# A change to a kernel

A Trainium2 kernel in Tile. Each change is traced through the code before it is run; then its result is given, and at the end why.

## The inputs

From the reference program:

~~~python
D_MODEL = 1024
BATCH = 1
SEQ = 512
DEPTH = 2
GRID_W = 64
N_MEM = 256
HEAD_DIM = 64
NA_HEADS = 6
NA_KH = 8
NA_KW = 16
DIL_PAIRS = ((128, 1), (512, 4), (2048, 16))
DIL_HEADS_PER_GROUP = 2
DIL_HEADS = 6
MEM_HEADS = 4
D_A = 384
D_B = 384
D_B_OUT = 128
D_M = 256
N_BRANCH = 3
D_IN = 3 * D_A + 3 * D_B + D_M + N_BRANCH * D_MODEL
D_FF = 2816
CONV_W = 3
Q_BLOCK = 128
RMS_EPS = 1e-6
NEG_INF = -1e30
kernel_name = 'hybrid_na_dilated_mem_encoder'
_drawn_inputs = setup_inputs
def setup_inputs(seed: int = 0) -> dict:
    key = jax.random.key(seed)
    ks = jax.random.split(key, 20)
    f32 = jnp.float32
    def nrm(k, shape, scale):
        return jax.random.normal(k, shape, f32) * scale
    def gain(k, shape):
        return 1.0 + 0.05 * jax.random.normal(k, shape, f32)
    return {
        'x': nrm(ks[0], (BATCH, SEQ, D_MODEL), 1.0),
        'mem': nrm(ks[1], (BATCH, N_MEM, D_MODEL), 1.0),
        'mem_norm_g': gain(ks[2], (D_MODEL,)),
        'g_pre_mix': gain(ks[3], (DEPTH, D_MODEL)),
        'w_in': nrm(ks[4], (DEPTH, D_MODEL, D_IN), D_MODEL ** -0.5),
        'rpb_na': nrm(ks[5], (DEPTH, NA_HEADS, 2 * NA_KH - 1, 2 * NA_KW - 1), 0.5),
        'w_mem_kv': nrm(ks[6], (DEPTH, D_MODEL, 2 * D_M), D_MODEL ** -0.5),
        'b_gate': nrm(ks[7], (DEPTH, N_BRANCH, D_MODEL), 0.1),
        'w_br_a': nrm(ks[8], (DEPTH, D_A, D_MODEL), D_A ** -0.5),
        'w_br_b': nrm(ks[9], (DEPTH, D_B_OUT, D_MODEL), D_B_OUT ** -0.5),
        'w_br_m': nrm(ks[10], (DEPTH, D_M, D_MODEL), D_M ** -0.5),
        'w_out': nrm(ks[11], (DEPTH, D_MODEL, D_MODEL), D_MODEL ** -0.5),
        'g_post_mix': gain(ks[12], (DEPTH, D_MODEL)),
        'g_pre_ffn': gain(ks[13], (DEPTH, D_MODEL)),
        'w_up': nrm(ks[14], (DEPTH, D_MODEL, 2 * D_FF), D_MODEL ** -0.5),
        'conv_w': nrm(ks[15], (DEPTH, CONV_W, 2 * D_FF), CONV_W ** -0.5),
        'conv_b': nrm(ks[16], (DEPTH, 2 * D_FF), 0.02),
        'w_down': nrm(ks[17], (DEPTH, D_FF, D_MODEL), D_FF ** -0.5),
        'g_post_ffn': gain(ks[18], (DEPTH, D_MODEL)),
    }
def setup_inputs(seed=0):
    import zlib
    import numpy as np
    out = dict(_drawn_inputs(seed))
    spreads = {}
    factors = {}
    for name, (base, spread) in spreads.items():
        noise = np.random.default_rng([zlib.crc32(name.encode()), seed]).standard_normal(out[name].shape)
        drawn = base * np.exp(spread * noise) if base else spread * noise
        out[name] = __import__('jax').numpy.asarray(drawn.astype(out[name].dtype))
    for name, factor in factors.items():
        out[name] = (out[name] * factor).astype(out[name].dtype)
    return out
~~~

## The kernel

This version passes the check below.

~~~python
import heapq
import concourse.bass as bass
import concourse.tile as tile
from concourse import mybir
from concourse._compat import with_exitstack
F32 = mybir.dt.float32
F32R = mybir.dt.float32r
AF = mybir.ActivationFunctionType
ALU = mybir.AluOpType
AX = mybir.AxisListType
D_MODEL = 1024
SEQ = 512
GRID_W = 64
N_MEM = 256
NA_HEADS = 6
MEM_HEADS = 4
D_FF = 2816
KD = D_MODEL // 128
NIN = 44
NFF = D_FF // 128
RMS_EPS = 1e-6
BIG = 1e30
HALVES = (slice(0, 256), slice(256, 512))
FULL = slice(0, 512)
FIRST = (0, 3, 6, 1, 4, 7)
ORDER = mybir.DependencyInfo(mybir.DependencyClass.NoSync, mybir.DependencyReason.DATA)
V_PRE, V_POST, V_PREF, V_POSTF, V_BG, V_CW, V_CB = 0, 8, 16, 24, 32, 56, 188
V_N = 232
LAT_QK, LAT_SM, LAT_T, LAT_V, LAT_T2 = 1.0, 4.5, 1.5, 2.0, 0.6
STEP_A, STEP_B, STEP_M = 9.0, 9.0, 5.5
SQG, LOG, GEN, KVE = {0: (), 1: ()}, {0: (), 1: ()}, 'GGVGVG', 'VVGG'
SD1 = 4.0
MARGIN = 0.3
SB = True
TAILG = (0, 2, 4, 6)
KVD, GWD, NG, LAT1 = 7.3, 1.0, 2, 12.0
class Woven:
    def __init__(self, tc):
        self.tc, self.nc = tc, tc.nc
        self.clk, self.seq = 0.0, 0
        self.jobs, self.waiting, self.flags = [], [], set()
        self.prev, self.busy = None, False
    def pe(self, inst, cost):
        ins = inst.ins
        if self.prev is not None:
            self.tc.add_manual_dep(ins, self.prev.name, ORDER, reason="issue order")
        self.prev = ins
        self.clk += cost
    def spawn(self, gen, delay=0.0):
        self.seq += 1
        heapq.heappush(self.jobs, (self.clk + delay, self.seq, gen))
    def _step(self):
        due, _, gen = heapq.heappop(self.jobs)
        self.clk = max(self.clk, due)
        self.busy = True
        got = next(gen, None)
        self.busy = False
        if got is None:
            return
        if isinstance(got, str):
            if got in self.flags:
                self.spawn(gen)
            else:
                self.waiting.append((got, gen))
        else:
            self.spawn(gen, got)
    def tick(self):
        while not self.busy and self.jobs and self.jobs[0][0] <= self.clk:
            self._step()
    def give(self, flag):
        self.flags.add(flag)
        for f, gen in [w for w in self.waiting if w[0] == flag]:
            self.spawn(gen)
        self.waiting = [w for w in self.waiting if w[0] != flag]
    def need(self, *flags):
        for f in flags:
            while f not in self.flags:
                self._step()
class Counted:
    def __init__(self, engine, wv, fixed, rate):
        self.engine, self.wv, self.fixed, self.rate, self.t = engine, wv, fixed, rate, 0.0
    def __getattr__(self, name):
        op = getattr(self.engine, name)
        def issue(*args, **kw):
            out = kw["out"] if "out" in kw else args[0]
            n = 1
            for d in out.shape[1:]:
                n *= d
            self.t = max(self.t, self.wv.clk) + self.fixed + n * self.rate
            return op(*args, **kw)
        return issue
@with_exitstack
def tile_hybrid_encoder(ctx, tc, xT, memT, memg, vecs, rpb, w_in, w_kv, w_bra, w_brb, w_brm,
                        w_out, w_up, w_down, c_ident, c_mask, c_tab0, c_tab1, out):
    nc = tc.nc
    depth = w_in.shape[0]
    const = ctx.enter_context(tc.tile_pool(name="const", bufs=1))
    wp = ctx.enter_context(tc.tile_pool(name="wp", bufs=3))
    mp = ctx.enter_context(tc.tile_pool(name="mp", bufs=32))
    hp = ctx.enter_context(tc.tile_pool(name="hp", bufs=16))
    tp = ctx.enter_context(tc.tile_pool(name="tp", bufs=2))
    sp = ctx.enter_context(tc.tile_pool(name="sp", bufs=12))
    ps_mm = ctx.enter_context(tc.tile_pool(name="ps_mm", bufs=3, space=bass.MemoryType.PSUM))
    ps_s = ctx.enter_context(tc.tile_pool(name="ps_s", bufs=2, space=bass.MemoryType.PSUM))
    ps_t = ctx.enter_context(tc.tile_pool(name="ps_t", bufs=2, space=bass.MemoryType.PSUM))
    ps_o = ctx.enter_context(tc.tile_pool(name="ps_o", bufs=1, space=bass.MemoryType.PSUM))
    uid, last_copy, last_act, crit, last_lo = [0], [None], [None], [None], {}
    wv = Woven(tc)
    def nm(s):
        uid[0] += 1
        return f"{s}_{uid[0]}"
    def big(dt=F32R, shape=(128, 512)):
        return mp.tile(list(shape), dt, tag="m", name=nm("m"))
    def htile(dt=F32R, shape=(128, 512)):
        return hp.tile(list(shape), dt, tag="h", name=nm("h"))
    def ktile(dt=F32R, shape=(128, 512)):
        return tp.tile(list(shape), dt, tag="ka", name=nm("ka"), bufs=12)
    def ytile(shape=(128, 512)):
        return tp.tile(list(shape), F32, tag="y", name=nm("y"), bufs=8)
    def small(tag, bufs, shape=(128, 256)):
        return tp.tile(list(shape), F32, tag=tag, name=nm(tag), bufs=bufs)
    def smalls(n=2):
        return sp.tile([128, n], F32, tag="st", name=nm("st"))
    def mmbank(shape=(128, 512)):
        return ps_mm.tile(list(shape), F32, tag="mm", name=nm("mm"))
    def sbank(shape=(128, 512)):
        return ps_s.tile(list(shape), F32, tag="s", name=nm("s"))
    def tbank(shape=(128, 512)):
        return ps_t.tile(list(shape), F32, tag="pt", name=nm("pt"))
    def obank(p=64):
        return ps_o.tile([p, 512], F32, tag="o", name=nm("o"))
    def f32(ap):
        return ap.bitcast(F32)
    G = nc.gpsimd
    ACT, V = Counted(nc.scalar, wv, 0.1, 0.8e-3), Counted(nc.vector, wv, 0.065, 1.05e-3)
    DUP, MDUP = G, G
    MSQ = G
    def ready(least):
        return max(least, max(ACT.t, V.t) - wv.clk + MARGIN)
    xs = [const.tile([128, 4, 512], F32, name=f"x{i}") for i in range(2)]
    x = [xs[k // 4][:, k % 4, :] for k in range(KD)]
    def load_x(half):
        for k in range(0, KD, 2):
            nc.sync.dma_start(out=xs[k // 4][:, k % 4:k % 4 + 2, half], in_=xT[:, k:k + 2, half])
    load_x(HALVES[0])
    eps = const.tile([128, 1], F32, name="eps")
    nc.gpsimd.memset(eps, RMS_EPS)
    ACT.activation(smalls(1), eps, AF.Sqrt)
    mean = const.tile([128, 1], F32, name="mean")
    nc.gpsimd.memset(mean, 1.0 / D_MODEL)
    zero = const.tile([128, 8], F32, name="zero")
    nc.gpsimd.memset(zero, 0.0)
    ident = const.tile([128, 128], F32, name="ident")
    nc.gpsimd.dma_start(out=ident, in_=c_ident)
    vec = const.tile([128, depth, V_N], F32, name="vec")
    nc.gpsimd.dma_start(out=vec, in_=vecs)
    mg = const.tile([128, KD], F32, name="mg")
    nc.gpsimd.dma_start(out=mg, in_=memg)
    mask = const.tile([128, 3, 256], F32, name="mask")
    tab0 = const.tile([128, 2, 515], F32, name="tab0")
    tab1 = const.tile([128, 2, 256], F32, name="tab1")
    def behind(ins, other):
        if other is not None and ins is not other:
            tc.add_manual_dep(ins, other.name, ORDER, reason="issue order")
    def split(src, hi, lo, eng=None):
        last_copy[0] = ACT.copy(hi, src).ins
        last_lo[eng or V] = (eng or V).tensor_sub(lo, src, f32(hi)).ins
    def weights(src, K, C, slot=None, eng=None, after=None):
        raw = wp.tile([128, K, C], F32, tag="wraw", name=nm("wraw"))
        nc.sync.dma_start(out=raw, in_=src)
        if slot is None:
            hi = wp.tile([128, K, C], F32R, tag="whi", name=nm("whi"), bufs=2)
            lo = wp.tile([128, K, C], F32R, tag="wlo", name=nm("wlo"), bufs=2)
            split(raw, hi, lo, eng)
            behind(last_copy[0], after)
            return [(hi[:, k, :], lo[:, k, :]) for k in range(K)]
        n = 512 // C
        w = []
        for k in range(0, K, n):
            c = min(n, K - k)
            hi, lo = slot(F32R, (128, c, C)), slot(F32R, (128, c, C))
            split(raw[:, k:k + c, :], hi, lo, eng)
            w += [(hi[:, i, :], lo[:, i, :]) for i in range(c)]
        return w
    def mm(ps, a, b, first, last, cost):
        wv.pe(nc.tensor.matmul(ps, a, b, start=first, stop=last), cost)
    def mm3(ps, a, b, first, last, n=512):
        (ah, al), (bh, bl) = a, b
        cost = max(n, 256) / 2400.0
        mm(ps, ah, bh, first, False, cost)
        mm(ps, ah, bl, False, False, cost)
        mm(ps, al, bh, False, last, cost)
    def transposes(ps, srcs):
        for i, s in enumerate(srcs):
            wv.pe(nc.tensor.transpose(ps[:, 128 * i:128 * i + 128], s, ident), 0.11)
    def linear(ps, w, rhs, cols=FULL, c0=0, k0=0, total=None):
        n = len(w)
        total = total or n
        for k in range(n):
            mm3(ps, [t[:, c0:c0 + 128] for t in w[k]], [t[:, cols] for t in rhs[k0 + k]],
                k0 + k == 0, k0 + k == total - 1, cols.stop - cols.start)
            wv.tick()
    def mm_stacked(ps, q, kh, kl, n):
        cost = n / 2400.0
        mm(ps, q, kh, True, False, cost)
        mm(ps, q, kl, False, True, cost)
    def part(hi, lo, src, scale):
        if scale is None:
            split(src, hi, lo)
        else:
            ACT.activation(hi, src, AF.Copy, scale=scale)
            V.scalar_tensor_tensor(out=lo, in0=src, scalar=scale, in1=f32(hi), op0=ALU.mult, op1=ALU.subtract)
    def stack_split(ps, tiles, scale=None, pv=lambda t: t, tv=lambda t: t):
        for t, row in zip(tiles, (0, 64)):
            part(tv(t[row:row + 64]), tv(t[64 - row:128 - row]), pv(ps[row:row + 64]), scale)
    def twice_split(ps, his, los, scale=None, eng=None):
        for hi, lo, row in zip(his, los, (0, 64)):
            own, other = slice(row, row + 64), slice(64 - row, 128 - row)
            part(hi[own], lo[own], ps[own], scale)
            eng.tensor_copy(hi[other], hi[own])
            eng.tensor_copy(lo[other], lo[own])
    def mm1(ps, a, b, first, last, n):
        mm(ps, a, b, first, last, 4 * n / 2400.0)
    def transpose_copy(srcs):
        ps = tbank()
        transposes(ps, srcs)
        t = big(F32)
        ACT.copy(t, ps)
        return t
    def transpose_split(srcs, slot=big):
        ps = tbank()
        transposes(ps, srcs)
        hi, lo = slot(), slot()
        split(ps, hi, lo)
        return hi, lo
    def sumsq_add(acc, src, first, slot=None, eng=None):
        if first:
            ACT.activation(acc, src, AF.Square)
        else:
            n = acc.shape[-1]
            sq = slot((128, 256)) if slot else small("sq2", 4) if n == 256 else small("sq", 1, (128, 512))
            ACT.activation(sq, src, AF.Square)
            (eng or V).tensor_add(acc, acc, sq)
    def acctile():
        return small("acc", 2, (128, 512))
    def rstd_job(accs, n, box):
        nb = n // 128
        bank = tbank((128, n + nb))
        pr, pt = bank[:, 0:n], bank[:, n:n + nb]
        for i, a in enumerate(accs):
            for b in range(nb):
                mm(pt[:, b:b + 1], a[:, 128 * b:128 * b + 128], mean, i == 0 and b == 0,
                   i == len(accs) - 1 and b == nb - 1, 0.11)
        rs = smalls(nb)
        crit[0] = ACT.activation(rs, pt, AF.Sqrt, bias=eps, scale=1.0).ins
        V.reciprocal(rs, rs)
        yield 0.8
        for b in range(nb):
            one = rs[:, b:b + 1]
            spread = bass.AP(one.tensor, one.offset, [list(one.ap[0]), [0, 128]])
            mm(pr[:, 128 * b:128 * b + 128], spread, ident, True, True, 0.22)
        box.append(pr)
    def normed(src, g, rs, hi, lo, eng=None):
        h32 = small("h32", 3)
        V.scalar_tensor_tensor(out=h32, in0=src, scalar=g, in1=rs, op0=ALU.mult, op1=ALU.mult)
        split(h32, hi, lo, eng)
    def raw_split(l, goff, k, src, hi, lo):
        g = vec[:, l, goff + k:goff + k + 1]
        ACT.activation(hi, src, AF.Copy, scale=g)
        V.scalar_tensor_tensor(out=lo, in0=src, scalar=g, in1=f32(hi), op0=ALU.mult, op1=ALU.subtract)
    def rtile():
        return tp.tile([128, 512], F32, tag="R", name=nm("R"), bufs=1)
    def scaled(ps, R):
        y = ytile()
        V.tensor_mul(y, ps, R)
        return y
    def pre_norm_job(l, goff, acc, hs, i):
        half, box = HALVES[i], []
        yield from rstd_job(acc if isinstance(acc, list) else [acc[:, half]], 256, box)
        for k in range(KD):
            normed(x[k][:, half], vec[:, l, goff + k:goff + k + 1], box[0], hs[k][0][:, half], hs[k][1][:, half],
                   G if k in LOG[l > 0 and goff == V_PRE] else V)
            crit[0] = last_copy[0]
            if k == 0:
                yield 1.2
            wv.give(f"h{l}.{goff}.{i}.{k}")
            yield 0.9
    def post_norm_tile(l, goff, m, ps, og, acc, cols, first, acc_cols=None):
        sumsq_add(acc[:, acc_cols or cols], ps, first)
        ACT.activation(og[m][:, cols], ps, AF.Copy, scale=vec[:, l, goff + m:goff + m + 1])
    def end_job(l, goff, og, acc, acc2, i, then, lat, more=()):
        half, box = HALVES[i], []
        yield lat
        yield from rstd_job([acc[:, half]] + list(more), 256, box)
        for k in range(KD):
            V.tensor_mul(og[k][:, half], og[k][:, half], box[0])
            (G if then is None and i and k in TAILG else V).tensor_add(x[k][:, half], x[k][:, half], og[k][:, half])
            if acc2 is not None:
                sumsq_add(acc2[:, half], x[k][:, half], k == 0, None, G if k in SQG[goff == V_POSTF] else V)
                yield 1.0
            else:
                nc.sync.dma_start(out=out[:, k, half], in_=x[k][:, half])
        if then is not None:
            yield 1.0
            yield from then(i)
    def factor_end_job(l, goff, og, acc, acc2, i, nxt):
        half, box = HALVES[i], []
        gnext, h, R = nxt
        yield ready(1.4)
        yield from rstd_job([acc[:, half]], 256, box)
        for k in range(KD):
            V.tensor_mul(og[k][:, half], og[k][:, half], box[0])
            V.tensor_add(x[k][:, half], x[k][:, half], og[k][:, half])
            raw_split(l, gnext, k, x[k][:, half], h[k][0][:, half], h[k][1][:, half])
            if k == 0:
                yield 0.6
            wv.give(f"h{l}.{gnext}.{i}.{k}")
            yield 1.05
        for k in range(KD):
            sumsq_add(acc2[:, half], x[k][:, half], k == 0)
        yield 3.5
        box = []
        yield from rstd_job([acc2[:, half]], 256, box)
        ACT.copy(R[:, half], box[0])
        if i == 1:
            yield 0.6
            wv.give(f"R{l}.{gnext}")
    def h_tiles():
        return [(htile(), htile()) for _ in range(KD)]
    def mem_norm_job(l, hm, slot):
        raws = []
        for k2 in range(KD // 2):
            t = slot(F32, (128, 2, N_MEM))
            nc.scalar.dma_start(out=t, in_=memT[:, 2 * k2:2 * k2 + 2, :])
            raws += [t[:, 0, :], t[:, 1, :]]
        acc = small("h32", 3)
        for k in range(KD):
            sumsq_add(acc, raws[k], k == 0, None, MSQ if l else V)
        yield 14.0
        box = []
        yield from rstd_job([acc], N_MEM, box)
        for k in range(KD):
            t = slot(F32R, (128, 2, N_MEM))
            normed(raws[k], mg[:, k:k + 1], box[0], t[:, 0, :], t[:, 1, :])
            hm.append((t[:, 0, :], t[:, 1, :]))
        yield 1.2
        wv.give(f"mem{l}")
    def mem_v_job(l, vT, vm):
        yield 1.2
        pt = sbank((128, 2, 128))
        transposes(pt.rearrange("p a b -> p (a b)"), [vT[:, 128 * j:128 * j + 128] for j in range(2)])
        t = big(F32R, (128, 2, 2, 2, 64))
        split(pt.rearrange("p a (b d) -> p a b d", b=2), t[:, :, :, 0, :], t[:, :, :, 1, :])
        vm.append(t)
        wv.give(f"vm{l}.{len(vm)}")
    def mem_kv(l, hm, km, vm, pre=()):
        wv.need(f"mem{l}")
        for m in range(4):
            w = pre[m] if pre else weights(w_kv[l, m], KD, 128)
            ps = mmbank((128, N_MEM))
            linear(ps, w, hm, slice(0, N_MEM))
            if m < 2:
                t, u = big(F32R, (128, 2, N_MEM)), big(F32R, (128, 2, N_MEM))
                twice_split(ps, (t[:, 0, :], t[:, 1, :]), (u[:, 0, :], u[:, 1, :]), None, MDUP)
                km.append((t, u))
            else:
                vT = big(F32, (128, 256))
                ACT.copy(vT, ps)
                wv.spawn(mem_v_job(l, vT, vm))
    def group_weights(srcs, engs):
        return [weights(s, KD, 128, big, e) for s, e in zip(srcs, engs)]
    def group_banks():
        return [mmbank(), mmbank(), sbank(), sbank(), obank(128), tbank()]
    def run_group(grp, hs, half, flag, cols=None, side=2):
        n = len(hs)
        ws, pss = grp
        for i in range(0, len(ws), side):
            for k in range(n):
                if flag:
                    wv.need(f"{flag}.{k}")
                rhs = [t[:, half] for t in hs[k]]
                for w, ps in zip(ws[i:i + side], pss[i:i + side]):
                    mm3(ps[:, cols or half], w[k], rhs, k == 0, k == n - 1, 256)
                wv.tick()
    def proj(l, m, hs, after=None):
        w = weights(w_in[l, m], KD, 128, after=after)
        ps = mmbank()
        linear(ps, w, hs)
        return ps
    def v_split(srcs):
        ps = tbank((128, 2, 2, 2, 64))
        transposes(ps.rearrange("p a b c d -> p (a b c d)"), srcs)
        out = []
        for a in range(2):
            t = big(F32R, (128, 2, 2, 2, 64))
            split(ps[:, a], t[:, :, :, 0, :], t[:, :, :, 1, :])
            out += [[t[:, b, c] for c in range(2)] for b in range(2)]
        return out
    def mm_values(po, v, p, cols, first, last, n, view=lambda t: t):
        cost = n / 2400.0
        for i in ((1, 0) if last else (0, 1)):
            if i == 0:
                mm(cols(po), v.rearrange("p a b -> p (a b)"), view(p[0]), first, last, cost)
            else:
                mm(cols(po[0:64]), v[:, 0, :], view(p[1]), False, False, cost)
    def out_split(po, hi, lo, view=lambda t: t):
        split(view(po[0:64]), hi, lo)
        V.tensor_add(lo, view(po[64:128]), f32(lo))
    def v_job(vT, vs, flag, transpose=v_split):
        yield ready(LAT_V)
        vs.append(transpose([vT[:, 128 * j:128 * j + 128] for j in range(4)]))
        yield 1.5
        wv.give(flag)
    def softmax_rows(P, S, negmax):
        den = smalls(1)
        ACT.activation(P, S, AF.Exp, bias=negmax, scale=-1.0, accum_out=den)
        V.reciprocal(den, den)
        V.tensor_scalar_mul(P, P, den)
    def a_block(ap):
        return ap.rearrange("p (i b c) -> p b i c", i=8, b=4)
    def a_q(ps, qkv):
        tiles = (big(), big())
        stack_split(ps, tiles, None, a_block, lambda t: t.rearrange("p (b i c) -> p b i c", b=4, i=8))
        qkv[0].append(tiles)
    def a_k(ps, qkv):
        kk = [ktile(F32R, (128, 528)) for _ in range(4)]
        for t in kk:
            nc.gpsimd.tensor_copy(t[:, 0:8], zero)
            nc.gpsimd.tensor_copy(t[:, 520:528], zero)
        inner = [t[:, 8:520] for t in kk]
        twice_split(ps, inner[:2], inner[2:], -0.125, DUP)
        qkv[1].append(kk)
    def a_v(ps, qkv, flag):
        vT = small("sq", 1, (128, 512))
        ps3 = ps.rearrange("p (r c) -> p r c", r=8)
        vv = vT.rearrange("p (j r c) -> p j r c", j=4, r=8)
        ACT.copy(vv[:, 1:4], ps3[:, :, 8:56].rearrange("p r (j c) -> p j r c", j=3))
        V.tensor_copy(vv[:, 0, :, 8:16], ps3[:, :, 0:8])
        V.tensor_copy(vv[:, 0, :, 0:8], ps3[:, :, 56:64])
        wv.spawn(v_job(vT, qkv[2], flag))
    def kwin(t, b):
        ap = t[:, 16 * b:16 * b + 480]
        return bass.AP(ap.tensor, ap.offset, [list(ap.ap[0]), [16, 2], [64, 8], [1, 16]])
    def a_bias(l, h):
        n01, n2r = ytile((128, 2, 256)), ytile((128, 2, 256))
        raw = n2r[:, 1, :]
        behind(nc.gpsimd.dma_start(out=raw, in_=rpb[l, h]).ins, last_lo.get(G))
        neg = (n01[:, 0, :], n01[:, 1, :], n01[:, 1, :], n2r[:, 0, :])
        for c, n in ((0, neg[0]), (1, neg[1]), (2, neg[3])):
            nc.gpsimd.tensor_sub(n, mask[:, c, :], raw)
        return neg
    def a_head_job(l, h, qkv, neg, oa):
        qs, ks, vs = qkv
        pr, row = h // 2, 64 * (h % 2)
        q, k, kl = qs[pr][h % 2], ks[pr][h % 2], ks[pr][2 + h % 2]
        P = []
        for bp in range(2):
            s = sbank((128, 2, 256))
            for b2 in range(2):
                b = 2 * bp + b2
                qsl = slice(128 * b, 128 * b + 128)
                mm_stacked(s[:, b2, :], q[:, qsl], kwin(k, b), kwin(kl, b), 256)
            S = ytile((128, 2, 256))
            for b2 in range(2):
                b = 2 * bp + b2
                m = smalls(1)
                V.tensor_tensor_reduce(out=S[:, b2, :], in0=s[:, b2, :], in1=neg[b],
                                               op0=ALU.add, op1=ALU.min, accum_out=m, scale=1.0, scalar=3e38)
                softmax_rows(S[:, b2, :], S[:, b2, :], m)
                P.append(S[:, b2, :])
            yield LAT_QK if bp == 0 else ready(LAT_SM)
        c0, c1 = slice(0, 128), slice(128, 256)
        t0 = transpose_split([P[0][:, c0], P[3][:, c1], P[0][:, c1], P[1][:, c0]])
        yield ready(LAT_T2)
        t1 = transpose_split([P[1][:, c1], P[2][:, c0], P[2][:, c1], P[3][:, c0]])
        yield ready(LAT_T)
        po = obank(128)
        four = lambda t: t.rearrange("p (b q) -> p b q", b=4)
        order = ((0, t0, 0, lambda t: four(t)[:, 0:4:3, :]), (2, t1, 0, lambda t: t[:, 128:384]),
                 (1, t0, 256, lambda t: t[:, 0:256]), (3, t1, 256, lambda t: t[:, 256:512]))
        for i, (j, t, off, cols) in enumerate(order):
            mm_values(po, vs[pr][j][h % 2], [u[:, off:off + 256] for u in t], cols, i == 0, i == 3, 256,
                      (lambda u: u.rearrange("p (b q) -> p b q", b=2)) if j == 0 else (lambda u: u))
        if h % 2 == 0:
            oa.append((big(), big()))
        dh, dl = oa[pr]
        out_split(po, a_block(dh[row:row + 64, :]), a_block(dl[row:row + 64, :]),
                  lambda t: four(t).rearrange("p b (i c) -> p b i c", i=8))
        yield 1.5
        wv.give(f"oa{l}.{h}")
    def b_cls(ap):
        return ap.rearrange("p (j r) -> p r j", r=4)
    def r3(t):
        return t.rearrange("p (r j) -> p r j", r=4)
    def b_q(g, ps, qkv):
        if g > 0:
            tiles = (big(F32), big(F32))
            for t, row in zip(tiles, (0, 64)):
                G.memset(t[64 - row:128 - row, :], 0.0)
                ACT.activation(r3(t[row:row + 64]), b_cls(ps[row:row + 64]), AF.Copy, scale=-0.125)
            qkv[0].append(tiles)
            return
        tiles = (big(), big())
        stack_split(ps, tiles, -0.125, b_cls, r3)
        qkv[0].append(tiles)
    def b_k(g, ps, qkv):
        if g > 0:
            t = big(F32)
            ACT.copy(r3(t), b_cls(ps))
            qkv[1].append(t)
            return
        kk = [big() for _ in range(4)]
        twice_split(ps, kk[:2], kk[2:], None, DUP)
        qkv[1].append(kk)
    def b_v(g, ps, qkv, flag):
        vT = small("sq", 1, (128, 512))
        if g == 0:
            ACT.copy(vT, ps)
        else:
            ACT.copy(r3(vT), b_cls(ps))
        wv.spawn(v_job(vT, qkv[2], flag, transpose_copy if g else v_split))
    def b_job(l, sl, cp, qkv, po, ob):
        qs, ks, vs = qkv
        row = 64 * sl
        P, S1 = [], ytile((128, 2, 256))
        for c2 in range(2):
            r = 2 * cp + c2
            rsl = slice(128 * r, 128 * r + 128)
            S = ytile()
            s0 = sbank()
            mm_stacked(s0, qs[0][sl][:, rsl], ks[0][sl], ks[0][2 + sl], 512)
            m0, m1 = smalls(1), smalls(1)
            V.tensor_tensor_reduce(out=S, in0=s0, in1=tab0[:, sl, 3 - r:515 - r],
                                           op0=ALU.add, op1=ALU.min, accum_out=m0, scale=1.0, scalar=3e38)
            s1 = sbank((128, 2, 128))
            for g in (1, 2):
                mm1(s1[:, g - 1, :], qs[g][sl][:, rsl], ks[g][:, rsl], True, True, 128)
            V.tensor_tensor_reduce(out=S1[:, c2, :], in0=s1.rearrange("p a b -> p (a b)"), in1=tab1[:, sl, :],
                                           op0=ALU.add, op1=ALU.min, accum_out=m1, scale=1.0, scalar=3e38)
            V.tensor_tensor(out=m0, in0=m0, in1=m1, op=ALU.min)
            d0, d1 = smalls(1), smalls(1)
            ACT.activation(S, S, AF.Exp, bias=m0, scale=-1.0, accum_out=d0)
            ACT.activation(S1[:, c2, :], S1[:, c2, :], AF.Exp, bias=m0, scale=-1.0, accum_out=d1)
            V.tensor_add(d0, d0, d1)
            V.reciprocal(d0, d0)
            V.tensor_scalar_mul(S, S, d0)
            V.tensor_scalar_mul(S1[:, c2, :], S1[:, c2, :], d0)
            P.append([S[:, 128 * i:128 * i + 128] for i in range(4)]
                     + [S1[:, c2, 128 * i:128 * i + 128] for i in range(2)])
            yield LAT_QK if c2 == 0 else ready(LAT_SM)
        tt = []
        for i in range(3):
            tt.append((transpose_copy if i == 2 else transpose_split)(
                [P[c2][2 * i + a] for a in range(2) for c2 in range(2)]))
            yield ready(LAT_T2) if i < 2 else ready(LAT_T)
        for kt in range(4):
            off = 256 * (kt % 2)
            mm_values(po, vs[0][kt][sl], [t[:, off:off + 256] for t in tt[kt // 2]],
                      lambda t: t[:, 256 * cp:256 * cp + 256], kt == 0 and cp == 0, kt == 3 and cp == 1, 256)
            if kt != 2:
                continue
            for g in (1, 2):
                for c2 in range(2):
                    r = 2 * cp + c2
                    vsl = slice(128 * r + row, 128 * r + row + 64)
                    off = 256 * (g - 1) + 128 * c2
                    mm1(po[0:64, 128 * r:128 * r + 128], vs[g][:, vsl], tt[2][:, off:off + 128], False, False, 128)
        if cp == 1:
            dh, dl = ob
            out_split(po, b_cls(dh[row:row + 64, :]), b_cls(dl[row:row + 64, :]), r3)
            yield 1.5
            wv.give(f"ob{l}.{sl}")
    def m_q(ps, qm):
        tiles = (ktile(), ktile())
        stack_split(ps, tiles, -0.125)
        qm.append(tiles)
    def m_head_job(l, h, qm, km, vm, om):
        pr, row = h // 2, 64 * (h % 2)
        q, (kh, kl) = qm[pr][h % 2], km[pr]
        P = []
        for qp in range(2):
            s = sbank((128, 2, 256))
            for q2 in range(2):
                qsl = slice(128 * (2 * qp + q2), 128 * (2 * qp + q2) + 128)
                mm_stacked(s[:, q2, :], q[:, qsl], kh[:, h % 2, :], kl[:, h % 2, :], 256)
            m = smalls(2)
            V.tensor_reduce(out=m, in_=s, op=ALU.min, axis=AX.X)
            S = ytile((128, 2, 256))
            for q2 in range(2):
                softmax_rows(S[:, q2, :], s[:, q2, :], m[:, q2:q2 + 1])
                P.append(S[:, q2, :])
            yield LAT_QK if qp == 0 else ready(LAT_SM)
        tt = []
        for kt in range(2):
            tt.append(transpose_split([P[q][:, 128 * kt:128 * kt + 128] for q in range(4)]))
            yield ready(LAT_T2) if kt == 0 else ready(LAT_T)
        po = obank(128)
        for kt in range(2):
            mm_values(po, vm[pr][:, kt, h % 2], tt[kt], lambda t: t, kt == 0, kt == 1, 512)
        if h % 2 == 0:
            om.append((big(), big()))
        dh, dl = om[pr]
        out_split(po, dh[row:row + 64, :], dl[row:row + 64, :])
        yield 1.5
        wv.give(f"om{l}.{h}")
    def attention_job(l, qkva, qkvb, qm, km, vm, oa, ob, om):
        neg = a_bias(l, 0)
        for h in range(NA_HEADS):
            yield f"va{l}.{h // 2}"
            nxt = a_bias(l, h + 1) if h + 1 < NA_HEADS else None
            wv.spawn(a_head_job(l, h, qkva, neg, oa))
            neg = nxt
            yield STEP_A
        for g in range(3):
            yield f"vb{l}.{g}"
        yield f"oa{l}.5"
        ob.append((ktile(), ktile()))
        for sl in range(2):
            po = obank(128)
            for cp in range(2):
                wv.spawn(b_job(l, sl, cp, qkvb, po, ob[0]))
                yield STEP_B
            yield f"ob{l}.{sl}"
        yield f"qm{l}"
        for h in range(MEM_HEADS):
            wv.spawn(m_head_job(l, h, qm, km, vm, om))
            yield STEP_M
    def gated(l, br, m, hs, wbr, c0, ob, acc):
        psg = proj(l, 20 + 8 * br + m, hs)
        gs = ytile()
        c = V_BG + 8 * br + m
        last_act[0] = ACT.activation(gs, psg, AF.Sigmoid, bias=vec[:, l, c:c + 1], scale=1.0).ins
        psb = mmbank()
        linear(psb, wbr, ob, FULL, c0)
        if br == 0:
            V.tensor_mul(acc[m], psb, gs)
        else:
            V.tensor_mul(gs, psb, gs)
            (V if br == 2 and m >= 6 else G).tensor_add(acc[m], acc[m], gs)
    def conv(l, m, ps, R):
        u, y = scaled(ps, R), ytile()
        col = lambda o: vec[:, l, o + m:o + m + 1]
        ACT.activation(y, u, AF.Identity, bias=col(V_CB), scale=col(V_CW + 44))
        V.scalar_tensor_tensor(out=y[:, 1:512], in0=u[:, 0:511], scalar=col(V_CW), in1=y[:, 1:512],
                                       op0=ALU.mult, op1=ALU.add)
        V.scalar_tensor_tensor(out=y[:, 0:511], in0=u[:, 1:512], scalar=col(V_CW + 88), in1=y[:, 0:511],
                                       op0=ALU.mult, op1=ALU.add)
        return y
    def sublayer_end(l, goff, w_of, rhs, n_half, then, lat=(1.4, 1.8), mid=None, fill=()):
        with tc.issue_after(last_act[0]):
            ACT.activation(smalls(1), eps, AF.Sqrt)
        og = [ytile() for _ in range(KD)]
        acc = acctile()
        acc2 = acctile() if then is not None else None
        n0 = KD - n_half
        total = len(rhs)
        def one(m, ps, parts, cols, first):
            k0 = 0
            for w in parts:
                w = w()
                linear(ps, w, rhs, cols, 0, k0, total)
                k0 += len(w)
            post_norm_tile(l, goff, m, ps, og, acc, cols, first)
        for m in range(n0):
            one(m, mmbank(), w_of(m, None), FULL, m == 0)
            if m < len(fill):
                fill[m]()
        ws = {m: [p() for p in w_of(m, m - n0)] for m in range(n0, KD)}
        if mid is not None:
            mid()
        more = []
        for i, half in enumerate(HALVES):
            order = list(range(n0, KD) if i == 0 else range(KD - 1, n0 - 1, -1))
            while order:
                n = 2 if n0 == 0 and i == 0 and len(order) == KD else 1
                pair, order = order[:n], order[n:]
                pss = [(sbank if SB and n0 == 0 and m % 2 else mmbank)((128, 256)) for m in pair]
                run_group(([sum(ws[m], []) for m in pair], pss), rhs, half, None, slice(0, 256))
                for m, ps in zip(pair, pss):
                    if then is None and i and not order:
                        more.append(small("sq2", 4))
                        post_norm_tile(l, goff, m, ps, og, more[0], half, True, slice(0, 256))
                    else:
                        post_norm_tile(l, goff, m, ps, og, acc, half, n0 == 0 and len(order) + len(pair) == KD and m == pair[0])
            if isinstance(then, tuple):
                wv.spawn(factor_end_job(l, goff, og, acc, acc2, i, then))
            else:
                wv.spawn(end_job(l, goff, og, acc, acc2, i, None if then is None else (lambda i: then(acc2, i)), lat[i], more))
    def first_squares(half):
        sqs = [ytile((128, 256)) for _ in range(KD)]
        for k in range(KD):
            ACT.activation(sqs[k], x[k][:, half], AF.Square)
            if k % 2:
                V.tensor_add(sqs[k], sqs[k], sqs[k - 1])
            if k in (3, 5):
                V.tensor_add(sqs[k], sqs[k], sqs[k - 2])
        return sqs[5::2]
    hs = h_tiles()
    wv.spawn(pre_norm_job(0, V_PRE, first_squares(HALVES[0]), hs, 0))
    gw = group_weights([w_in[0, m] for m in FIRST[:2]], (V, G))
    load_x(HALVES[1])
    wv.need(f"h0.{V_PRE}.0.{KD - 1}")
    with tc.issue_after(last_copy[0]):
        sqs = first_squares(HALVES[1])
    wv.spawn(pre_norm_job(0, V_PRE, sqs, hs, 1), SD1)
    gw += group_weights([w_in[0, m] for m in FIRST[2:]], (V, G, V, G))
    for t, c in ((mask, c_mask), (tab0, c_tab0), (tab1, c_tab1)):
        nc.sync.dma_start(out=t, in_=c)
    hm = []
    wv.spawn(mem_norm_job(0, hm, big), 6.0)
    km, vm = [], []
    for l in range(depth):
        pss = group_banks()
        for i in range(2):
            run_group((gw, pss), hs, HALVES[i], f"h{l}.{V_PRE}.{i}")
        fence = crit[0]
        if l == 0:
            mem_kv(l, hm, km, vm)
        qkva, qkvb, qm, oa, ob, om = ([], [], []), ([], [], []), [], [], [], []
        wv.spawn(attention_job(l, qkva, qkvb, qm, km, vm, oa, ob, om))
        for pr in range(3):
            for i, evac in enumerate((a_q, a_k, a_v)):
                ps = pss[3 * pr + i] if pr < 2 else proj(l, 3 * i + pr, hs, fence if i < 2 else None)
                evac(ps, qkva, *([f"va{l}.{pr}"] if i == 2 else []))
        for g in range(3):
            if g > 0:
                wv.need(f"oa{l}.{2 * g - 1}")
            b_q(g, proj(l, 9 + g, hs), qkvb)
            b_k(g, proj(l, 12 + g, hs), qkvb)
            b_v(g, proj(l, 15 + g, hs), qkvb, f"vb{l}.{g}")
        wv.need(f"oa{l}.5")
        for i in range(2):
            m_q(proj(l, 18 + i, hs), qm)
        wv.give(f"qm{l}")
        acc = [None] * KD
        for m in range(KD):
            if m == 4:
                wv.need(f"ob{l}.1")
            acc[m] = big(F32)
            gated(l, 0, m, hs, weights(w_bra[l, m], 3, 128, big), 0, oa, acc)
        for m in range(KD):
            if m % 4 == 0:
                wb = weights(w_brb[l, m // 4], 1, 512, big)
            gated(l, 1, m, hs, wb, 128 * (m % 4), ob, acc)
        wv.need(*[f"om{l}.{h}" for h in range(MEM_HEADS)])
        ms = []
        for m in range(KD):
            if m % 2 == 0:
                wb = weights(w_brm[l, m // 2], 2, 256, big)
            gated(l, 2, m, hs, wb, 128 * (m % 2), om, acc)
            hi, lo = big(), big()
            split(acc[m], hi, lo)
            ms.append((hi, lo))
        up = (0, 22, 1, 23)
        hs, R, gw = h_tiles(), rtile(), []
        sublayer_end(l, V_POST, lambda m, i: [lambda: weights(w_out[l, m], KD, 128, None if i in (None, 3) else ktile)],
                     ms, 4, (V_PREF, hs, R), fill=[lambda m=m: gw.extend(group_weights([w_up[l, m]], (V,))) for m in up])
        pss = dict(zip(up, (sbank(), sbank(), obank(128), mmbank())))
        rest = [m for j in range(NFF) for m in (j, j + NFF) if m not in pss]
        ahead = [weights(w_up[l, rest[0]], KD, 128)]
        for i in range(2):
            run_group((gw, list(pss.values())), hs, HALVES[i], f"h{l}.{V_PREF}.{i}", None, 4)
        fs, held, flag = [], [], f"R{l}.{V_PREF}"
        def mixed(j, pair):
            ys = [conv(l, j + NFF * i, p, R) for i, p in enumerate(pair)]
            last_act[0] = ACT.activation(ys[0], ys[0], AF.Gelu_apprx_tanh).ins
            V.tensor_mul(ys[0], ys[0], ys[1])
            hi, lo = (big if j < 16 else ktile)(), (big if j < 16 else ktile)()
            split(ys[0], hi, lo)
            fs.append((hi, lo))
        for j in range(NFF):
            pair = []
            for m in (j, j + NFF):
                if m in pss:
                    pair.append(pss[m])
                    continue
                w = ahead.pop()
                rest.pop(0)
                if rest:
                    ahead.append(weights(w_up[l, rest[0]], KD, 128))
                pair.append(mmbank())
                linear(pair[-1], w, hs)
                if held:
                    wv.need(flag)
                    mixed(*held.pop(0))
            held.append((j, pair))
            if not rest:
                ahead.append(weights(w_down[l, 0, :, 0:8, :], 8, 128))
            if j > 2 or j == NFF - 1:
                while held:
                    mixed(*held.pop(0))
        def w_of(m, i):
            return [lambda p0=p0, pn=pn: ahead.pop() if ahead else weights(w_down[l, m, :, p0:p0 + pn, :], pn, 128,
                                                 htile if i is not None and (i == 1 or p0 == 16) else None)
                    for p0, pn in ((0, 8), (8, 8), (16, 6))]
        if l == depth - 1:
            sublayer_end(l, V_POSTF, w_of, fs, 2, None)
            while wv.jobs:
                wv._step()
        else:
            hm, km, vm = [], [], []
            wv.spawn(mem_norm_job(l + 1, hm, htile), 20.0)
            box, pre = [], []
            def then(a, i, l=l, box=box):
                if i == 0:
                    box.extend(h_tiles())
                return pre_norm_job(l + 1, V_PRE, a, box, i)
            gw = []
            def kv_ahead(l=l, pre=pre, gw=gw):
                pre.append(weights(w_kv[l + 1, 0], KD, 128, htile))
                yield KVD
                for i in (1, 2, 3):
                    yield 0.9
                    pre.append(weights(w_kv[l + 1, i], KD, 128, big, G if KVE[i] == 'G' else V))
                wv.give(f"kv{l + 1}")
                for m in range(NG):
                    yield GWD
                    gw.extend(group_weights([w_in[l + 1, FIRST[m]]], [G if GEN[m] == 'G' else V]))
                wv.give(f"gw{l + 1}")
            sublayer_end(l, V_POSTF, w_of, fs, 1, then, (1.4, LAT1), lambda: wv.spawn(kv_ahead()))
            wv.need(f"kv{l + 1}")
            mem_kv(l + 1, hm, km, vm, pre)
            wv.need(f"gw{l + 1}")
            gw += group_weights([w_in[l + 1, m] for m in FIRST[NG:]], [G if e == 'G' else V for e in GEN[NG:]])
            wv.need(f"h{l + 1}.{V_PRE}.0.0")
            hs = box
def _consts():
    import numpy as np
    f32 = np.float32
    ident = np.eye(128, dtype=f32)
    mask = np.empty((3, 128, 256), f32)
    for n, b in enumerate((0, 1, 3)):
        c = 16 * b + np.arange(16)
        kc = 16 * b - 8 + np.arange(32)
        start = np.clip(c - 8, 0, GRID_W - 16)[:, None]
        ok = (kc[None, :] >= start) & (kc[None, :] < start + 16)
        ok = np.broadcast_to(ok.reshape(1, 16, 2, 1, 16), (8, 16, 2, 8, 16)).reshape(128, 256)
        mask[n] = np.where(ok, 0.0, BIG)
    mask = np.ascontiguousarray(mask.transpose(1, 0, 2))
    slopes = (f32(2.0) ** (-f32(8.0) * np.arange(1, 7, dtype=f32) / f32(6.0))).astype(f32)
    j = np.arange(128)
    dj = j[:, None] - j[None, :]
    tab0 = np.empty((128, 2, 515), f32)
    tab1 = np.empty((128, 2, 2, 128), f32)
    for s in range(2):
        d = np.abs(np.arange(515)[None, :] - 3 - 4 * j[:, None])
        tab0[:, s] = np.where(d <= 64, slopes[s] * d.astype(f32), BIG)
        d = np.abs(4 * dj).astype(f32)
        tab1[:, s, 0] = np.where(np.abs(dj) <= 64, slopes[2 + s] * d, BIG)
        tab1[:, s, 1] = np.where(dj % 4 == 0, slopes[4 + s] * d, BIG)
    return {"c_ident": ident, "c_mask": mask,
            "c_tab0": tab0, "c_tab1": tab1.reshape(128, 2, 256)}
def _layout(inputs):
    import numpy as np
    g = {k: np.asarray(v) for k, v in inputs.items()}
    L = g["w_in"].shape[0]
    def tiles(w, c):
        d, n = w.shape[1:]
        return np.ascontiguousarray(w.reshape(L, d // 128, 128, n // c, c).transpose(0, 3, 2, 1, 4))
    def cols(v):
        return v.reshape(L, -1, 128)
    a = {}
    a["xT"] = np.ascontiguousarray(g["x"][0].T.reshape(KD, 128, SEQ).transpose(1, 0, 2))
    a["memT"] = np.ascontiguousarray(g["mem"][0].T.reshape(KD, 128, N_MEM).transpose(1, 0, 2))
    a["memg"] = np.ascontiguousarray(g["mem_norm_g"].reshape(KD, 128).T)
    vec = np.concatenate([cols(g["g_pre_mix"]), cols(g["g_post_mix"]), cols(g["g_pre_ffn"]), cols(g["g_post_ffn"]),
                          cols(g["b_gate"]), cols(g["conv_w"]), cols(g["conv_b"])], axis=1)
    a["vecs"] = np.ascontiguousarray(vec.transpose(2, 0, 1))
    pad = np.zeros((L, NA_HEADS, 15, 31 + 32), g["rpb_na"].dtype)
    pad[..., 16:47] = g["rpb_na"]
    i, cc, t, r, c = np.ogrid[:8, :16, :2, :8, :16]
    a["rpb"] = np.ascontiguousarray(pad[:, :, r - i + 7, 16 * t + c - 8 - cc + 31].reshape(L, NA_HEADS, 128, 256))
    a["w_in"] = tiles(g["w_in"], 128)
    a["w_kv"] = tiles(g["w_mem_kv"], 128)
    a["w_bra"] = tiles(g["w_br_a"], 128)
    a["w_brb"] = tiles(g["w_br_b"], 512)
    a["w_brm"] = tiles(g["w_br_m"], 256)
    a["w_out"] = tiles(g["w_out"], 128)
    a["w_up"] = tiles(g["w_up"], 128)
    a["w_down"] = tiles(g["w_down"], 128)
    a.update(_consts())
    return a
_INS = ["xT", "memT", "memg", "vecs", "rpb", "w_in", "w_kv", "w_bra", "w_brb", "w_brm", "w_out", "w_up", "w_down",
        "c_ident", "c_mask", "c_tab0", "c_tab1"]
def kernel(**inputs):
    import numpy as _np
    import concourse.bacc as _bacc
    import concourse.tile as _tile
    from concourse import mybir as _mybir
    from concourse.bass_utils import run_bass_kernel_spmd as _run
    nc = _bacc.Bacc("TRN2", target_bir_lowering=False, num_devices=1)
    laid = _layout(inputs)
    arrays, args = {}, []
    for name in _INS:
        a = laid[name]
        arrays[f"in_{name}_dram"] = a
        args.append(nc.dram_tensor(f"in_{name}_dram", a.shape, _mybir.dt.from_np(a.dtype), kind="ExternalInput").ap())
    args.append(nc.dram_tensor("out_0_dram", (128, KD, SEQ), F32, kind="ExternalOutput").ap())
    with _tile.TileContext(nc) as tc:
        tile_hybrid_encoder(tc, *args)
    r = _run(nc, [arrays], core_ids=[0])
    got = r.results[0]["out_0_dram"]
    return _np.ascontiguousarray(got.transpose(1, 0, 2).reshape(D_MODEL, SEQ).T)[None]
~~~

## The check

Each version is built for the chip and then run in the instruction-level simulator with its race detector on. The run must end, and the outputs must be finite and agree with the reference within bounds. A version can fail by a data race, a semaphore race, a deadlock, NaN or inf, wrong values, a read of memory that it has not written, or a refusal by the build. The simulator fills memory that was never written with NaN and refuses most reads of bytes that still belong to an earlier tile. Tile gives a tile its slot at its first write; tiles of one tag take their slots in the order in which the code first writes them, while other ready work may be reordered; a deadlock over slots is found when the kernel is built.

## Change 1, to the kernel above

~~~diff
--- before.py
+++ after.py
@@ -139,10 +139,11 @@
         return max(least, max(ACT.t, V.t) - wv.clk + MARGIN)
     xs = [const.tile([128, 4, 512], F32, name=f"x{i}") for i in range(2)]
     x = [xs[k // 4][:, k % 4, :] for k in range(KD)]
-    def load_x(half):
-        for k in range(0, KD, 2):
+    def load_x(half, ks=range(0, KD, 2)):
+        for k in ks:
             nc.sync.dma_start(out=xs[k // 4][:, k % 4:k % 4 + 2, half], in_=xT[:, k:k + 2, half])
-    load_x(HALVES[0])
+    g0 = const.tile([128, KD], F32, name="g0")
+    nc.scalar.dma_start(out=g0, in_=vecs[:, 0, V_PRE:V_PRE + KD])
     eps = const.tile([128, 1], F32, name="eps")
     nc.gpsimd.memset(eps, RMS_EPS)
     ACT.activation(smalls(1), eps, AF.Sqrt)
@@ -165,9 +166,15 @@
     def split(src, hi, lo, eng=None):
         last_copy[0] = ACT.copy(hi, src).ins
         last_lo[eng or V] = (eng or V).tensor_sub(lo, src, f32(hi)).ins
-    def weights(src, K, C, slot=None, eng=None, after=None):
-        raw = wp.tile([128, K, C], F32, tag="wraw", name=nm("wraw"))
-        nc.sync.dma_start(out=raw, in_=src)
+    def load_w(src, K, C, ks=None, raw=None):
+        if raw is None:
+            raw = wp.tile([128, K, C], F32, tag="wraw", name=nm("wraw"))
+        ks = ks or slice(0, K)
+        nc.sync.dma_start(out=raw[:, ks, :], in_=src[:, ks, :])
+        return raw
+    def weights(src, K, C, slot=None, eng=None, after=None, raw=None):
+        if raw is None:
+            raw = load_w(src, K, C)
         if slot is None:
             hi = wp.tile([128, K, C], F32R, tag="whi", name=nm("whi"), bufs=2)
             lo = wp.tile([128, K, C], F32R, tag="wlo", name=nm("wlo"), bufs=2)
@@ -264,8 +271,7 @@
         h32 = small("h32", 3)
         V.scalar_tensor_tensor(out=h32, in0=src, scalar=g, in1=rs, op0=ALU.mult, op1=ALU.mult)
         split(h32, hi, lo, eng)
-    def raw_split(l, goff, k, src, hi, lo):
-        g = vec[:, l, goff + k:goff + k + 1]
+    def raw_split(g, src, hi, lo):
         ACT.activation(hi, src, AF.Copy, scale=g)
         V.scalar_tensor_tensor(out=lo, in0=src, scalar=g, in1=f32(hi), op0=ALU.mult, op1=ALU.subtract)
     def rtile():
@@ -311,7 +317,7 @@
         for k in range(KD):
             V.tensor_mul(og[k][:, half], og[k][:, half], box[0])
             V.tensor_add(x[k][:, half], x[k][:, half], og[k][:, half])
-            raw_split(l, gnext, k, x[k][:, half], h[k][0][:, half], h[k][1][:, half])
+            raw_split(vec[:, l, gnext + k:gnext + k + 1], x[k][:, half], h[k][0][:, half], h[k][1][:, half])
             if k == 0:
                 yield 0.6
             wv.give(f"h{l}.{gnext}.{i}.{k}")
@@ -378,7 +384,7 @@
             for k in range(n):
                 if flag:
                     wv.need(f"{flag}.{k}")
-                rhs = [t[:, half] for t in hs[k]]
+                rhs = [t if half == FULL else t[:, half] for t in hs[k]]
                 for w, ps in zip(ws[i:i + side], pss[i:i + side]):
                     mm3(ps[:, cols or half], w[k], rhs, k == 0, k == n - 1, 256)
                 wv.tick()
@@ -695,27 +701,67 @@
             if k in (3, 5):
                 V.tensor_add(sqs[k], sqs[k], sqs[k - 2])
         return sqs[5::2]
-    hs = h_tiles()
-    wv.spawn(pre_norm_job(0, V_PRE, first_squares(HALVES[0]), hs, 0))
-    gw = group_weights([w_in[0, m] for m in FIRST[:2]], (V, G))
+    def first_norm_job(i, R):
+        half, box = HALVES[i], []
+        sqs = first_squares(half)
+        yield 2.0
+        yield from rstd_job(sqs, 256, box)
+        if i == 0:
+            ACT.copy(R[:, half], box[0])
+        for k in range(KD):
+            normed(x[k][:, half], g0[:, k:k + 1], box[0], hs[k][0][:, half], hs[k][1][:, half])
+            crit[0] = last_copy[0]
+            if k == 0:
+                yield 1.2
+            wv.give(f"h0.{V_PRE}.{i}.{k}")
+            yield 0.9
+    hs, R = h_tiles(), rtile()
+    nc.gpsimd.memset(R[:, HALVES[1]], 1.0)
+    xg = [big(F32R, (128, 2, 256)) for _ in range(KD)]
+    xg = [(t[:, 0, :], t[:, 1, :]) for t in xg]
+    gw, raws = [], []
+    hi_lo = [([], []) for _ in range(2)]
+    for n in range(2):
+        load_x(HALVES[0], (2 * n,))
+        if n == 0:
+            raws = [load_w(w_in[0, m], KD, 128, slice(0, 4)) for m in FIRST[:2]]
+        else:
+            for m, raw in zip(FIRST, raws):
+                load_w(w_in[0, m], KD, 128, slice(4, 8), raw)
+    load_x(HALVES[0], (4, 6))
+    parts = [[], []]
+    for n in range(2):
+        for k in (2 * n, 2 * n + 1):
+            raw_split(g0[:, k:k + 1], x[k][:, HALVES[0]], *xg[k])
+        for part_, raw in zip(parts, raws):
+            hi, lo = big(F32R, (128, 4, 128)), big(F32R, (128, 4, 128))
+            split(raw[:, 4 * n:4 * n + 4, :], hi, lo)
+            part_ += [(hi[:, i, :], lo[:, i, :]) for i in range(4)]
+    for k in range(4, KD):
+        raw_split(g0[:, k:k + 1], x[k][:, HALVES[0]], *xg[k])
+    gw = parts
+    gw += group_weights([w_in[0, m] for m in FIRST[2:4]], (V, V))
     load_x(HALVES[1])
-    wv.need(f"h0.{V_PRE}.0.{KD - 1}")
-    with tc.issue_after(last_copy[0]):
-        sqs = first_squares(HALVES[1])
-    wv.spawn(pre_norm_job(0, V_PRE, sqs, hs, 1), SD1)
-    gw += group_weights([w_in[0, m] for m in FIRST[2:]], (V, G, V, G))
+    wv.spawn(first_norm_job(1, R), 9.0)
+    wv.spawn(first_norm_job(0, R), 24.0)
+    pss = group_banks()
+    run_group((gw, pss[:2]), xg, FULL, None, HALVES[0])
+    gw += group_weights([w_in[0, m] for m in FIRST[4:]], (V, V))
     for t, c in ((mask, c_mask), (tab0, c_tab0), (tab1, c_tab1)):
         nc.sync.dma_start(out=t, in_=c)
-    hm = []
-    wv.spawn(mem_norm_job(0, hm, big), 6.0)
-    km, vm = [], []
+    run_group((gw[2:], pss[2:]), xg, FULL, None, HALVES[0])
+    run_group((gw, pss), hs, HALVES[1], f"h0.{V_PRE}.1")
+    hm, km, vm = [], [], []
+    wv.spawn(mem_norm_job(0, hm, big), 10.0)
     for l in range(depth):
-        pss = group_banks()
-        for i in range(2):
-            run_group((gw, pss), hs, HALVES[i], f"h{l}.{V_PRE}.{i}")
+        if l == 0:
+            wv.need(f"h0.{V_PRE}.0.{KD - 1}")
+            pss = [scaled(ps, R) for ps in pss]
+        else:
+            pss = group_banks()
+            for i in range(2):
+                run_group((gw, pss), hs, HALVES[i], f"h{l}.{V_PRE}.{i}")
         fence = crit[0]
-        if l == 0:
-            mem_kv(l, hm, km, vm)
         qkva, qkvb, qm, oa, ob, om = ([], [], []), ([], [], []), [], [], [], []
         wv.spawn(attention_job(l, qkva, qkvb, qm, km, vm, oa, ob, om))
         for pr in range(3):
@@ -728,6 +774,8 @@
             b_q(g, proj(l, 9 + g, hs), qkvb)
             b_k(g, proj(l, 12 + g, hs), qkvb)
             b_v(g, proj(l, 15 + g, hs), qkvb, f"vb{l}.{g}")
+            if g == 0 and l == 0:
+                mem_kv(l, hm, km, vm)
         wv.need(f"oa{l}.5")
         for i in range(2):
             m_q(proj(l, 18 + i, hs), qm)
~~~

### Trace

1. The diff, in order.
 - `load_x` takes a `ks`. The early `load_x(HALVES[0])` goes, and `g0` [128,8] is loaded on the scalar queue.
 - `load_w` splits the `wraw` load; `weights` accepts a `raw`.
 - `raw_split` takes its gain as an AP, and `factor_end_job` follows.
 - `run_group` accepts rhs tiles of 256 columns under `FULL`.
 - `first_norm_job` is new. `R` is allocated early, and `xg` takes eight `m` tiles.
 - Layer 0's group runs half 0 on un-normalised x, half 1 on `hs`, then `scaled(ps, R)`.
 - `mem_kv` for layer 0 moves behind group 0 of the b projections.

2. Who writes the bytes of `g0`, x and raw? `g0` comes from `vecs[:, 0, 0:8]`, which are the pre-mix gains (`V_PRE` = 0), so the result is the same as `vec[:, 0, k]`. x half 0 is loaded by k = 0, then 2, then (4, 6), each moving two k. That covers 0..7 before `raw_split` reads them. raw of `FIRST[0]` and `FIRST[1]` gets 0:4 and then 4:8, and each `split` reads `4*n:4*n+4`. All bytes are written under the same tile, and Tile tracks the DMAs. `wraw` has three slots. Two are held by `raws`, and the next weights take the third and then freed ones. This closes.

3. Do the group indices match? In the first call `gw` holds four weights and `pss[:2]` two banks. At i = 2, `pss[2:4]` is empty, so zip yields nothing and only ticks happen. The second call pairs `gw[2:]` with `pss[2:]`, four each. The third pairs six with six. `half == FULL` returns t, 256 columns wide, into `ps[:, 0:256]`. Shapes agree.

4. Does half 1's `start` harm half 0? The Trainium skill's PSUM page says `first_mm` clears bits, not data, over the whole bank. Half 0's chain is complete in each bank before half 1's first matmul, because PE order is chained by `wv.pe`. The partial sums are therefore final by then and keep their data.

5. Are the values equal? Half 0 holds W·(g x), and the rstd per column comes in `R[:, 0:256]` by `ACT.copy(R[:, half], box[0])` for i = 0. Half 1 uses normalised `hs` and `R` = 1.0 from the memset. `scaled` multiplies both. `wv.need(h0.0.0.7)` traces the R copy before `scaled`, so both halves of R are written. The product takes one PSUM and one SBUF input, which is legal.

6. The evacuations now read SBUF `y` tiles. `V.tensor_sub(lo, src, f32(hi))` has src and hi both at `row`, so the two SBUF inputs start in the same quadrant. The vector page's hang condition needs different ones. Closed.

7. `y` has eight slots. Job 1 takes eight for squares at clock 9, and its adds and rstd matmuls release them by about 11. Job 0 takes eight at 24, released at about 26. Then six `scaled` tiles are evacuated with no tick between them (pr = 0 and 1 use `pss` directly), and only afterwards does `a_bias` take two. No cycle.

8. PSUM `pt` has two slots: `pss[5]` holds one, and an rstd bank the other. Job 1 runs 9, 11, 11.8, and its last `normed` is near 20, before job 0 at 24. So job 1's bank has had its last read before job 0's is written, and two slots suffice. `o`, `s` and `mm` are released by `scaled` before the heads and the later projections take them.

9. `m` slots at the start: xg 8, parts 8, two weights 8, two more 8, which is 32, the exact count. Later tiles wait for xg, whose last readers are earlier on PE. Closed.

10. Does the moved `mem_kv` overfill `m`? Now `hm` (8 tiles, raws freed once normalised) lives through the early heads. Estimating the clock: main reaches layer 0 at about 34.5, `va0.0` at about 46.7, so heads start near 46.7, 55.7, 64.7 and 73.7. The b projections of g = 0 end near 73, and `mem_kv` runs to about 85.

11. At head 3's transposes (about 79 to 80), counting all of pr 1 and pr 2 gives a 8, oa 4, b 8, hm 8, km 2, t0/t1 4, which is 34 against 32. Correction: the q tile of a head is last read by its own QK, already ahead on PE, so pr 1's two q tiles are free. The a count is 6 and the total is 32. It fits.

12. What if km of m = 1 is written before t1? Then 34 are wanted. `hm` tile k is last read by matmul k of m = 3. The values matmuls follow t1 by at least `ready(LAT_T)` = 1.5 of clock, several k steps. If t1 falls near the end of m = 2, hm tiles 0 and 1 free before PE reaches the values. If it falls early in m = 2, nothing frees and a cycle closes. By step 10's estimate t1 comes just before km 1, so km 1 waits only for t0/t1, which free without it. The margin is small.

13. The first `vT` after m = 2: head 3's v tiles are gone (a 4, oa 4, b 8, hm 8, km 4 = 28), so it and `vm` fit. Even if head 3 were late, hm tile 0 frees at m = 3, k = 0, ahead of the vT transposes delayed by 1.2. Closed.

14. Remaining. `h32` has three slots: the mem `acc` holds one until its rstd, and `normed` uses the others. `fence` is the last copy of job 0, traced before the a projections. `rtile` has one slot, and layer 0's `R` is last read by `scaled`, before the FFN `R`. `hm, km, vm` are bound before the loop. `mem0` is given near 57, before `need`. `g0` adds 32 bytes.

15. Weighing: data flow, shapes, banks and values all close. The riskiest change is the longer life of `hm` in tag `m`, closed by the release of q tiles after `mm_stacked` and by `hm` freeing tile by tile. The clock estimate there is thin, so a build-time slot deadlock is the main alternative. The forecast is a pass.

Verdict before the run: it passes the check (chance of passing: 66 in 100).

### Result

The version deadlocked.

~~~text
DeadlockException: Deadlock detected!
Tile m_280_1367 (needed by I-1369, InstTensorCopy from kernel.py::90) is waiting for a slot of tag 'm' of pool 'mp' (bufs=32); all of that tag's slots are held by m_125_753, m_126_754, m_152_859, m_153_862, m_155_870, m_156_873, m_181_988, m_183_993, m_185_998, m_187_1003, m_189_1008, m_191_1013, m_193_1018, m_195_1023, m_205_1052, m_206_1053, m_212_1073, m_213_1076, m_223_1127, m_224_1128, m_225_1129, m_226_1130, m_246_1218, m_247_1219, m_249_1228, m_250_1229, m_256_1268, m_257_1269, m_263_1308, m_264_1309, m_273_1342, m_274_1343.
Tile pt_291_1421 (needed by I-1422, InstMatmult from kernel.py::202) is waiting for a slot of tag 'pt' of pool 'ps_t' (bufs=2); all of that tag's slots are held by pt_279_1362, pt_288_1389.
Tile whi_335_1602 (needed by I-1604, InstTensorCopy from kernel.py::90) is waiting for a slot of tag 'whi' of pool 'wp' (bufs=2); all of that tag's slots are held by whi_296_1434, whi_323_1542.
Tile wraw_381_1820 (needed by I-1821, InstDMACopy from kernel.py::173) is waiting for a slot of tag 'wraw' of pool 'wp' (bufs=3); all of that tag's slots are held by wraw_334_1600, wraw_358_1699, wraw_373_1776.
If the tiles on a line above must be live at the same time, raise bufs= for their tag or give some of them another tag.
  line 947, in kernel: with _tile.TileContext(nc) as tc:
~~~

## Trying a fix

Steps 11 and 12 counted one head's transposes, and the wrong head. Recounting `nm`, `m_280` is head 2's t0, traced after step one of `mem_kv`'s m = 2. The 32 holders: q of pr 2 (125, 126), `v` of all three pairs (6), `hm` 181 to 195 (8), `b_q` 205 and `b_k` 223 to 226 (6), `oa[0]` 246, head 1's t0 and t1 (249, 263), km (256, 273). `pt_279` and `pt_288` (the b `v_split`) wait behind `m_280`, so `pt_291`'s transpose stops PE before head 1's values and m = 3, which would free slots. The moved `mem_kv` stacks `hm` and km on the b tiles. A repair can take four tiles out of `m`; in `ka`, pair 0's four `kk` are already free.

~~~diff
--- before.py
+++ after.py
@@ -360,5 +360,5 @@
         vm.append(t)
         wv.give(f"vm{l}.{len(vm)}")
-    def mem_kv(l, hm, km, vm, pre=()):
+    def mem_kv(l, hm, km, vm, pre=(), slot=big):
         wv.need(f"mem{l}")
         for m in range(4):
@@ -367,5 +367,5 @@
             linear(ps, w, hm, slice(0, N_MEM))
             if m < 2:
-                t, u = big(F32R, (128, 2, N_MEM)), big(F32R, (128, 2, N_MEM))
+                t, u = slot(F32R, (128, 2, N_MEM)), slot(F32R, (128, 2, N_MEM))
                 twice_split(ps, (t[:, 0, :], t[:, 1, :]), (u[:, 0, :], u[:, 1, :]), None, MDUP)
                 km.append((t, u))
@@ -776,5 +776,5 @@
             b_v(g, proj(l, 15 + g, hs), qkvb, f"vb{l}.{g}")
             if g == 0 and l == 0:
-                mem_kv(l, hm, km, vm)
+                mem_kv(l, hm, km, vm, (), ktile)
         wv.need(f"oa{l}.5")
         for i in range(2):
~~~

Instruction order is unchanged. Without km, `m` holds 28 at `m_280`; head 2's t0 and the b `v_split` fill 32. Head 2's t1 then waits, but one `pt` slot is free and m = 3 frees `hm` tile by tile. In `ka`, km's four, `m_q`'s four and `ob`'s two make ten of twelve; layer 1 keeps `big`. No space is added. The risk is a later slot shortage where heads overlap, or a fault this deadlock hid. Chance of passing: 77 in 100.

The patched version passed the check.

The pass bears out the shortage of `m` slots and shows that taking four km tiles out of the tag is enough; the forecast's fill of 32 was not itself observed, and the patched version was not run on a chip. That as many as four tiles must leave the tag was not tested. Two labels of the recount are wrong: `m_263` is head 2's t0, and `m_280` is head 1's t1. The names show this. 231 to 244 are an `a_bias` and head 2's two score steps, traced before head 1's t0 at 248, so under the backlog that `ready` reads head 2's t0 falls due before head 1's t1. 265 to 272 are an `a_bias` and head 3's first score step. The totals do not change; in the forecast it is head 1's t1 that fills `m` together with the b `v_split`. The patch cures the fault for the check: code order and the late `mem_kv` stay, and the change loses nothing. It gives up four `ka` slots in layer 0 until the memory heads have read km.

## Why change 1 failed

The rule: a slot of a tag returns only after its tile's last use, and `wv.pe` chains every matmul and transpose in issue order. A wait for a slot whose release lies further down that chain can never end if the chain cannot reach that release before the waiting write is done. Here it could not, because both `pt` banks waited for `m` slots and the next transpose needed a bank. Before the change, layer 0's `mem_kv` ran ahead of `attention_job`, so `hm` was gone before any head's transposes or b tile was written. The `whi` and `wraw` waits follow from PE standing still.

On a chip. The build stops while the instructions are being ordered, so no program exists and nothing reaches a chip.

The trace in hindsight. Steps 11 to 13 went wrong, at the right place. Step 11 says "the total is 32. It fits" after assuming that by head 3 pair 0 was finished. The message shows all three `v_split` pairs of branch a held, so a head of pair 0 had not yet run its values matmuls, and two heads' transposes were live together.

The lag was readable: `yield ready(LAT_SM)` waits for `max(ACT.t, V.t) - wv.clk + MARGIN`, while `attention_job` spawns the next head after `STEP_A` regardless. `mem_norm_job` and the evacuations add to that backlog. For the heads, steps 11 and 12 took only the floor of `ready`. Step 10's order was off too: by the tile numbers, head 3's first scores are traced in m = 1 of `mem_kv`, not just after the b projections of g = 0.

Step 12 named the right kind of cycle, a transpose split early in m = 2 while nothing of `hm` frees, then dismissed it with "By step 10's estimate". Step 13 leaned on `hm` tile 0 freeing at m = 3, k = 0, a point that PE did not reach. Step 15 ranked the risk first and still called it closed. In the patched version that release can come, because the four tiles of km no longer compete for the tag.

To carry over. When a change moves the consumer of a long-lived set of tiles later in a chained PE order, count every tile of that tag over a range of positions of the delayed jobs, including the backlog that `ready` adds. A total that exactly equals `bufs` at one estimated clock does not close the question.
